# A change to a kernel

A Trainium2 kernel in raw Bass. Each change is traced through the code before it is run; then its result is given, and at the end why.

## The inputs

From the reference program:

~~~python
D_MODEL = 1024
BATCH = 1
SEQ = 128
DEPTH = 2
DEC_BATCH = 1
DEC_SEQ = 256
PAST_LEN = 128
GRID_W = 64
N_EVEN = (DEPTH + 1) // 2
N_ODD = DEPTH // 2
CONV_DIM = 512
CONV_K = 3
POOL_WINDOWS = (2, 4, 8, 16)
N_POOL = 4
POOL_DIM = 512
POOL_GROUP = POOL_DIM // N_POOL
EVEN_IN = 3 * CONV_DIM + POOL_DIM
EVEN_MIX = CONV_DIM + POOL_DIM
N_HEADS = 8
QK_NOPE = 128
QK_ROPE = 64
QK_HEAD = QK_NOPE + QK_ROPE
V_DIM = 128
Q_RANK = 384
KV_RANK = 256
ROPE_THETA = 10000.0
Q_BLOCK = 128
FNET_GROUPS = 4
FNET_GROUP_DIM = 64
FNET_DIM = FNET_GROUPS * FNET_GROUP_DIM
ODD_IN = Q_RANK + KV_RANK + QK_ROPE + FNET_DIM
ODD_MIX = N_HEADS * V_DIM + FNET_DIM
D_FF = 2816
N_EXPERTS = 8
TOP_K = 2
D_FF_EXPERT = 1792
ALPHA = (2 * DEPTH) ** 0.25
BETA = (8 * DEPTH) ** -0.25
LN_EPS = 1e-5
RMS_EPS = 1e-6
kernel_name = "hybrid_diffusion_prefix_trunk_step"
~~~

The reference program's inputs, by name, type and shape:

~~~text
x_prompt: float32 [1, 128, 1024]
x_sample: float32 [1, 256, 1024]
cache_ckv: float32 [1, 1, 128, 256]
cache_kpe: float32 [1, 1, 128, 64]
c: float32 [1, 1024]
c_ctx: float32 [1024]
ada_w: float32 [2, 1024, 6144]
ada_b: float32 [2, 6144]
ln_g: float32 [2, 2, 1024]
ln_b: float32 [2, 2, 1024]
ev_w_in: float32 [1, 1024, 2048]
ev_conv_w: float32 [1, 3, 512]
ev_pool_w: float32 [1, 4, 128, 128]
ev_pool_scale: float32 [1, 512]
ev_w_out: float32 [1, 1024, 1024]
ffn_w_gate: float32 [1, 1024, 2816]
ffn_w_up: float32 [1, 1024, 2816]
ffn_w_down: float32 [1, 2816, 1024]
od_w_in: float32 [1, 1024, 960]
od_q_norm: float32 [1, 384]
od_kv_norm: float32 [1, 256]
od_w_q_b: float32 [1, 384, 1536]
od_w_kv_b: float32 [1, 256, 2048]
od_fnet_w: float32 [1, 256, 256]
od_w_out: float32 [1, 1280, 1024]
moe_router: float32 [1, 1024, 8]
moe_w_gate: float32 [1, 8, 1024, 1792]
moe_w_up: float32 [1, 8, 1024, 1792]
moe_w_down: float32 [1, 8, 1792, 1024]
~~~

## The kernel

This version passes the check below. Parts that the changes do not touch are left out, as marked.

~~~python
from contextlib import ExitStack
import numpy as np
import concourse.bass as bass
from concourse import mybir
F32 = mybir.dt.float32
F32R = mybir.dt.float32r
I32 = mybir.dt.int32
ALU = mybir.AluOpType
ACT = mybir.ActivationFunctionType
AX = mybir.AxisListType
P = 128
D = 1024
KD = D // P
SEQ, DEC, PAST = 128, 256, 128
TOK = SEQ + DEC
NG = TOK // P
# ... lines 17 to 28 left out
NE = 8
# ... lines 30 to 40 left out
CODES = 3 * NE
# ... lines 42 to 49 left out
def base_constants():
    n = np.arange(P)
    row = lambda v: np.tile(np.asarray(v, np.float32)[None, :], (P, 1))
    cand = [(e, r) for e in range(NE) for r in (1, 2)]
    return columns([
        ("ident", np.eye(P)),
        ("iota", row(n)),
        ("before", (n[:, None] < n[None, :]).astype(np.float32)),
        ("ones", np.ones((P, P))),
        ("expert", row(np.tile(np.arange(NE), NG))),
        ("item", row(np.arange(TABLE))),
        ("cand_code", row([e + NE * r for e, r in cand])),
        ("cand_expert", row([e for e, _ in cand])),
        ("base", row([j if j < NE else 0 for j in range(TABLE)])),
        ("eps", row([LN_EPS])),
    ])
def odd_constants():
# ... lines 67 to 81 left out
    return columns([
        ("cos", np.tile(np.cos(ang).T, (2, 1))),
        ("sin", np.tile(np.sin(ang).T, (2, 1))),
# ... lines 85 to 88 left out
def pool_counts():
    out = np.zeros((NPOOL, TOK), np.float32)
# ... lines 91 to 114 left out
        before = self.used[slot]
# ... lines 116 to 125 left out
def plan():
    r = Ring()
    for p in range(NPANEL):
        r.unit(("ada", p), p % 4, 1)
# ... lines 130 to 133 left out
    for n, at in ((8, 2), (9, 3), (10, 1), (11, 2)):
        r.unit(("ada", n), at, 1)
    before_ff = list(r.used)
    for name, at in ((("ada", 12), 1), (("odin", 0), 2), (("odin", 1), 3), (("ada", 13), 0)):
# ... lines 138 to 141 left out
    for name, at in ((("odout", 0), 1), (("odout", 1), 2), (("ada", 15), 3), (("ada", 14), 1)):
# ... lines 143 to 149 left out
def build(nc, x_prompt, x_sample, cache_ckv, cache_kpe, c, c_ctx, ada_w, ada_b, ln_g, ln_b, ev_w_in, ev_conv_w,
# ... lines 151 to 154 left out
    with ctx:
# ... lines 156 to 165 left out
        X = sb("x", [P, NG, D])
        HT = sb("ht", [P, KD, TOK])
        GB = sb("gate_rows", [P, 2, D])
        LG = sb("ln_gain", [P, D])
        LB = sb("ln_bias", [P, D])
        T = sb("temp", [P, D])
        CST = sb("constants", [P, BASE_ROWS.shape[1]])
        MT = sb("mod_cols", [P, DEPTH, 6 * KD, 2])
        ROWS = sb("rows", [NROWS, P])
        BROWS = sb("mod_bias_rows", [DEPTH * 6 * KD, P])
        COLS = sb("cols", [P, NROWS])
        BCOLS = sb("mod_bias", [P, DEPTH * 6 * KD])
# ... lines 178 to 183 stand in the diff
        SCR = sb("scratch", [P, SCRATCH])
        scratch_at = nc.sbuf_base - 4 * SCRATCH
        PS = ctx.enter_context(nc.psum_tensor("ps", [P, 8, 512], F32))
        def cst(name, rows=P):
            at, n = BASE[name]
            return CST[0:rows, at:at + n]
        ident = cst("ident")
        def carve(*parts):
            at, out = 0, []
            for n in parts:
                out.append(SCR[:, at:at + n])
                at += n
# ... lines 196 to 198 left out
        UX, UB, Z, UP, ICNT, SA, SBB, CV, MIX, PW = carve(
            4 * TOK, 4 * TOK, 4 * ZW, 4 * UW, 4 * TOK, UW, UW, ZW, 8 * TOK, 4 * P)
# ... lines 201 to 206 left out
        SIL, HF = carve(TOK, TOK)
        HFS = nc.alloc_sbuf_tensor_at("sb_split_hidden", [P, 2, 2, TOK], F32R, offset=scratch_at + 4 * 1024)
        HX = AS[:, :].rearrange("p (s k n) -> p s k n", s=2, k=KD)
        (U, KDUP, CK, QHT, CKT, KPT, OC, FNW, GT, AT) = carve(
            NG * ODD_IN, 4 * P, KVR, 3 * TOK, 2 * 512, 512, ODD_ROWS.shape[1], 2 * FD, 2 * TOK, 4992)
# ... lines 212 to 215 left out
        FT = r4(AT[:, 1536:1536 + 2 * TOK], 2)
        cut = np.cumsum([0, 2 * TOK, TOK, 256, 1024, 1024, 2 * TOK, 2 * TOK])
# ... lines 218 to 220 left out
        dft = lambda name: DC[:, DFT[name][0]:DFT[name][0] + DFT[name][1]]
        (HK, YACC, PM, PG, ESIL, EH, POSA, GA, MS) = carve(
            NG * D, NG * D, TOK, TOK, UCOL, UCOL, CODES * NG, CODES * NG, 900)
        HK, YACC, PM, PG = (r4(a, n) for a, n in ((HK, NG), (YACC, NG), (PM, NG), (PG, NG)))
        XES = AS[:, 0:2 * D].rearrange("p (s n) -> p s n", s=2)
        EHS = AS[:, 2 * D:2 * D + 2 * UCOL].rearrange("p (s n) -> p s n", s=2)
        YS = AS[:, 2 * D + 2 * UCOL:4 * D + 2 * UCOL].rearrange("p (s n) -> p s n", s=2)
        PT = AS[:, 4 * D + 2 * UCOL:4 * D + 2 * UCOL + TOK]
        landed = [sem(f"landed{s}") for s in range(4)]
        used = [sem(f"used{s}") for s in range(4)]
        names = """cst_in rows_in x_in stored lnp_in pw_in icnt_in oddc_in cache_in kvn_in
            fnw_in rout_in out_done kv_out rows_t cols_ready sc_ready mm_a mm_b st_a st_b cols_t cols_done mt_ready
# ... lines 233 to 239 stand in the diff
        s = {n: sem(n) for n in names}
        (cst_in, rows_in, x_in, stored, lnp_in, pw_in, icnt_in, oddc_in, cache_in, kvn_in,
         fnw_in, rout_in, out_done, kv_out, rows_t, cols_ready, sc_ready, mm_a, mm_b, st_a, st_b, cols_t, cols_done, mt_ready,
# ... lines 243 to 249 stand in the diff
        raw_in = [sem(f"raw_in{r}") for r in range(RING)]
        ring, ring_before_ff, pair_base = plan()
        FF_ITERS = (UNITS_FF - 1) // 2
        pieces = Pieces()
        FF_FIRST = [pieces.take(2) for _ in range(4)] + [pieces.take(1)]
        ff_n, ff_landed = pieces.n, list(pieces.landed)
        FF_UNIT_LANDED = [32 if (r - ff_n) % RING < 4 else 16 for r in range(RING)]
        pieces.skip(RING * (UNITS_FF - 1), [(UNITS_FF - 1) * v for v in FF_UNIT_LANDED])
        FF_LAST = pieces.take(1)
        E_FIRST = [pieces.take(2) for _ in range(4)]
        e_n, e_landed = pieces.n, list(pieces.landed)
        E_UNIT_LANDED = [32 if (r - e_n) % RING < 4 else 16 for r in range(RING)]
# ... lines 262 to 281 left out
        def more_items(eng):
            eng.wait_ge(tab_ready, 1)
            return eng.value_load(TAB[0:1, 0:1], min_val=NE - 1, max_val=TABLE - 4)
# ... lines 285 to 287 left out
        def _(sp):
# ... lines 289 to 299 left out
            def raw_free(n, more=0):
                if isinstance(n, int) and n < RING:
                    return
                sp.wait_ge(lo_done, n - (RING - 1) + more)
            def gate_up_piece(piece, gate, up, more=0):
                n, at, _ = piece
                raw_free(n, more)
# ... lines 307 to 317 left out
            def ff_gate_up(piece, u, c):
                cols = bass.ds(u * UCOL, UCOL)
                gate_up_piece(piece, fg[:, 2 * c:2 * c + 2, cols], fu[:, 2 * c:2 * c + 2, cols], more=int(c == 0))
            def ff_down(piece, u, b):
                down_piece(piece, fd[:, bass.ds(u, 1), b, :])
            def moe_gate_up(piece, e, u, c, more=0):
                one, rows, cols = bass.ds(e, 1), slice(2 * c * P, (2 * c + 2) * P), slice(u * UCOL, (u + 1) * UCOL)
                gate_up_piece(piece, moe_w_gate[0, one, rows, cols].rearrange("e (k p) n -> p (e k) n", p=P),
                              moe_w_up[0, one, rows, cols].rearrange("e (k p) n -> p (e k) n", p=P), more)
# ... lines 327 to 329 left out
            def moe_item(i, e, e_next):
                for u in range(UNITS_E):
                    for c in range(4):
                        last = u == UNITS_E - 1
                        moe_gate_up(e_piece(i * UNITS_E + u, c), e_next if last else e, 0 if last else u + 1, c,
                                    more=int((u, c) == (0, 3)))
                    for b in range(2):
                        moe_down(e_piece(i * UNITS_E + u, 4 + b), e, 2 * u + b)
            def ada(n):
                l, p = divmod(n, NPANEL)
                load(("ada", n), ada_w[l, :, p * PANEL:(p + 1) * PANEL])
            sp.dma_start(CST[:, :], base_rows).then_inc(cst_in, 16)
            sp.wait_ge(rows_in, 128)
            for n in range(NPANEL):
                ada(n)
# ... lines 345 to 351 left out
            for n in (8, 9):
                ada(n)
# ... lines 354 to 356 left out
            for n in (10, 11):
                ada(n)
# ... lines 359 to 367 left out
            ada(12)
            for t in range(2):
                load(("odin", t), od_w_in[0, :, t * 480:(t + 1) * 480])
            ada(13)
# ... lines 372 to 389 left out
            for c in range(4):
                moe_gate_up(E_FIRST[c], 0, 0, c)
            ada(15)
            ada(14)
            moe_item(0, 0, 1)
            more = more_items(sp)
            with sp.Fori(0, more) as j:
                e = sp.value_load(TAB[0:1, bass.ds(j + 2 + TABLE, 1)], min_val=0, max_val=NE - 1)
                e_next = sp.value_load(TAB[0:1, bass.ds(j + 3 + TABLE, 1)], min_val=0, max_val=NE - 1)
# ... lines 399 to 406 left out
        def _(pool):
            ch = Chain(pool, pool_chain)
            def store_gate(n):
                l, j = divmod(n, 2)
                pool.wait_ge(gates_out, n + 1)
# ... lines 412 to 432 left out
            pool.dma_start(ROUT[:, :, :], moe_router[0].rearrange("(k p) e -> p k e", p=P)).then_inc(rout_in, 16)
# ... lines 434 to 482 left out
        def _(act):
# ... lines 484 to 500 left out
            def modulate(st):
                l, j = divmod(st, 2)
                act.wait_ge(mt_ready, st) if st else act.wait_ge(cols_done, MIXER_PANELS)
                for q in (0, 1, 2, 3, 5):
# ... lines 505 to 507 left out
                    for b in range(4):
                        k = half * 4 + b
                        last = nc.scalar.activation(HT[:, k, g * P:(g + 1) * P], PS[:, q, b * P:(b + 1) * P], ACT.Identity,
# ... lines 511 to 514 left out
            for t in range(12):
                act.wait_ge(u_ps, t + 1)
                if t >= 4:
                    dst = (UX, UB)[t // 4 - 1]
                    nc.scalar.copy(dst[:, t % 4, :], PS[:, t % 4, 0:TOK]).then_inc(u_act, 1)
                else:
                    act.wait_ge(z_pad, 2)
                    for tok, at, n in SEGU:
                        last = nc.scalar.copy(UP[:, t % 4, at:at + n], PS[:, t % 4, tok:tok + n])
                    last.then_inc(u_act, 1)
            for g in range(NPOOL):
                act.wait_ge(pm_ps, g + 1)
                nc.scalar.activation(MIX[:, 4 + g, :], PS[:, 6 + g % 2, 0:TOK], ACT.Identity,
# ... lines 528 to 530 left out
            def high(piece, used_up):
# ... lines 532 to 535 left out
                nc.scalar.copy(WS[:, at, 0, :], RAW[:, at, :]).then_inc(hi_done, 1)
            def ff_hidden(f, b):
                act.wait_ge(g_ps, f + 1)
                nc.scalar.activation(SIL, PS[:, 6, 0:TOK], ACT.Silu).then_inc(sil, 1)
                act.wait_ge(ff_h, f + 1)
                nc.scalar.copy(HFS[:, b, 0, :], HF).then_inc(fh_hi, 1)
            act.wait_ge(ht_d, 2)
            act.wait_ge(ht_a, 10)
            for k in range(KD):
                if k == 0:
                    act.wait_ge(used[3], ring_before_ff[3])
                nc.scalar.copy(HX[:, 0, k, :], HT[:, k, :]).then_inc(hx_hi, 1)
# ... lines 548 to 562 left out
            for q in range(2 * NG):
                h, g = divmod(q, NG)
                act.wait_ge(odi_ps, q + 1)
                nc.scalar.copy(U[:, g, h * 480:(h + 1) * 480], PS[:, q, 0:480]).then_inc(odu, 1)
            act.wait_ge(odu, 2 * NG)
            for g in range(NG):
                for b, (lo, n) in enumerate(((0, QR), (QR, KVR))):
                    last = nc.scalar.activation(T[:, b * 512:b * 512 + n], U[:, g, lo:lo + n], ACT.Square,
# ... lines 571 to 577 left out
            for q in range(6):
                act.wait_ge(odt_ps, q + 1)
                if q < 3:
                    ins = nc.scalar.activation(QHT[:, q, :], PS[:, q, 0:TOK], ACT.Identity, scale=COLS[:, 16 + q:17 + q])
                elif q < 5:
                    ins = nc.scalar.copy(CKT[:, q - 3, :], PS[:, q, :])
                else:
                    ins = nc.scalar.copy(KPT, PS[:, q, :])
                ins.then_inc(odt_a, 1)
            act.wait_ge(o_ready, 1)
            with act.Fori(0, NH // 2) as i:
                for q in range(3):
                    act.wait_ge(pj_ps, i * 7 + q + 1)
                    nc.scalar.copy(QN[:, q, :] if q < 2 else QP, PS[:, q, 0:TOK]).then_inc(pj_a, 1)
                for cc in range(NC6 + 2):
                    if cc < NC6:
                        n = P * (keys(COMBOS[cc][1])[1] - keys(COMBOS[cc][1])[0])
                        act.wait_ge(nmax, i * NC6 + cc + 1)
                        if cc >= 2:
                            act.wait_ge(pt_ps, i * NC6 + cc - 1)
                        nc.scalar.activation(PB[:, cc % 2, 0:n], PS[:, cc % 2, 0:n], ACT.Exp, scale=SCALE,
                                             bias=SM[:, 104 + cc % 2:105 + cc % 2],
                                             accum_out=SM[:, 106 + cc % 2:107 + cc % 2]).then_inc(e_done, 1)
                    if cc >= 2:
                        b = cc - 2
                        n = P * (keys(COMBOS[b][1])[1] - keys(COMBOS[b][1])[0])
                        act.wait_ge(pt_ps, i * NC6 + b + 1)
# ... lines 605 to 610 stand in the diff
                act.wait_ge(hkt_ps, q + 1)
                nc.scalar.copy(HK[:, g, half * 512:(half + 1) * 512], PS[:, 1 + q, :]).then_inc(hk, 1)
            act.wait_ge(d_ready, 1)
            nc.scalar.activation(MS[:, 3:6], MS[:, 0:3], ACT.Exp).then_inc(ex_ready, 1)
            def dispatched(i):
                act.wait_ge(disp_ps, i + 1)
                nc.scalar.copy(XES[:, 0, :], PS[:, 4:6, :].rearrange("p a n -> p (a n)")).then_inc(xe_hi, 1)
            def y_out(i):
                act.wait_ge(yd, i)
                nc.scalar.copy(YS[:, 0, :], PS[:, 2:4, :].rearrange("p a n -> p (a n)")).then_inc(ysb, 1)
            def item(i, first):
                for u in range(UNITS_E):
                    v = i * UNITS_E + u
                    act.wait_ge(gu_ps, v + 1)
                    nc.scalar.activation(ESIL, PS[:, 0, 0:UCOL], ACT.Silu).then_inc(esil, 1)
                    if u == UNITS_E - 1:
                        dispatched(i + 1)
                    for c in range(2):
                        high(e_piece(v, c), e_used(v, c))
                    if u == 0 and not first:
                        y_out(i)
                    act.wait_ge(t_ps, v + 1)
# ... lines 633 to 645 stand in the diff
            y_out(more + 1)
            sqrt_ln(11)
        @block.vector
        def _(dve):
            ch = Chain(dve, dve_chain)
            V = nc.vector
            for ct in range(4):
                V.memset(Z[:, ct, :], 0.0)
                V.memset(UP[:, ct, :], 0.0).then_inc(z_pad, 1) if ct >= 2 else V.memset(UP[:, ct, :], 0.0)
            dve.wait_ge(z_pad, 2)
            dve.wait_ge(rows_t, 1)
            V.tensor_copy(COLS[:, :], PS[:, 0, 0:NROWS]).then_inc(cols_ready, 1)
            ch(V.tensor_copy(BCOLS[:, :], PS[:, 0, NROWS:NROWS + DEPTH * 6 * KD]))
# ... lines 659 to 663 left out
            def ada(group, between={}):
                def cols(n):
                    l, p = divmod(n, NPANEL)
                    k = PANEL // P
                    at = l * 6 * KD + p * k
                    dve.wait_ge(cols_t, n + 1)
                    V.tensor_tensor(MT[:, l, p * k:(p + 1) * k, :], PS[:, 7, 384:384 + 2 * k].rearrange("p (k c) -> p k c", c=2),
                                    BCOLS[:, at:at + k].unsqueeze(2).broadcast_to([P, k, 2]), ALU.add).then_inc(cols_done, 1)
                for n in group:
                    if n > group[0]:
                        cols(n - 1)
                    dve.wait_ge(mm_a, n + 1)
                    if n >= 2:
                        dve.wait_ge(cols_t, n - 1)
                    V.tensor_copy(STG[:, n % 2, 0:384], PS[0:2, 6, 0:384]).then_inc(st_a, 1)
                    dve.wait_ge(mm_b, n + 1)
                    V.tensor_copy(STG[:, n % 2, 384:768], PS[0:2, 7, 0:384]).then_inc(st_b, 1)
                    if n in between:
                        between[n]()
                cols(group[-1])
                for n in GATES_AT.get(group[-1], ()):
                    a = slice(2 * (n % 2), 2 * (n % 2) + 2)
                    dve.wait_ge(gates_t, GATES_AT[group[-1]][-1] + 1)
                    if n >= 2:
                        dve.wait_ge(stored, 16 * (n - 1))
                    V.tensor_copy(GS[:, a, :], PS[0:KD, 6, 256 * (n % 2):256 * (n % 2) + 256].rearrange("k (a p) -> k a p", a=2))\
                        .then_inc(gates_out, 1)
                for st in FOLDS_AT.get(group[-1], ()):
                    l, j = divmod(st, 2)
                    dve.wait_ge(cols_done, group[-1] + 1)
                    lg, lb = (COLS[:, at + (st - 1) * KD:at + st * KD].unsqueeze(2).broadcast_to([P, KD, 2]) for at in (35, 67))
                    shift, scale = (MT[:, l, (3 * j + i) * KD:(3 * j + i + 1) * KD, :] for i in range(2))
                    tmp = T[:, 0:2 * KD].rearrange("p (k c) -> p k c", c=2)
                    ch(V.tensor_tensor(tmp, scale, lb, ALU.mult))
                    ch(V.tensor_tensor(shift, shift, tmp, ALU.add))
                    V.tensor_tensor(scale, scale, lg, ALU.mult).then_inc(mt_ready, 1)
# ... lines 700 to 707 left out
            def layer_norm(st, n_sd, y_of):
                dve.wait_ge(lnp_in, 48 * (st + 1))
                def residual(g):
# ... lines 711 to 714 left out
                    ch(V.tensor_tensor(T[:, :], y, GB[:, min(g, 1), :], ALU.mult))
                    ch(V.scalar_tensor_tensor(x, x, ALPHA, T[:, :], ALU.mult, ALU.add))
# ... lines 717 to 740 left out
            def modulate(st):
# ... lines 742 to 744 left out
                for k in range(4):
                    last = V.tensor_scalar(HT[:, k, 2 * P:3 * P], PS[:, 4, k * P:(k + 1) * P],
# ... lines 747 to 749 left out
            ada(range(NPANEL), {3: lambda: modulate(0)})
# ... lines 751 to 769 left out
            def split_h():
                for k in range(KD):
                    dve.wait_ge(hx_hi, k + 1)
                    V.tensor_tensor(HX[:, 1, k, :], HT[:, k, :], HX[:, 0, k, :].bitcast(F32), ALU.subtract).then_inc(hx_lo, 1)
            ada(range(8, 12), {8: lambda: modulate(1), 10: split_h})
            def low(piece):
                n, at, _ = piece
                dve.wait_ge(hi_done, n + 1)
                V.tensor_tensor(WS[:, at, 1, :], RAW[:, at, :], WS[:, at, 0, :].bitcast(F32), ALU.subtract)\
                    .then_inc(lo_done, 1)
            def ff_hidden(f, b):
# ... lines 781 to 784 left out
                V.tensor_tensor(HF, SIL, PS[:, 7, 0:TOK], ALU.mult).then_inc(ff_h, 1)
                dve.wait_ge(fh_hi, f + 1)
                V.tensor_tensor(HFS[:, b, 1, :], HF, HFS[:, b, 0, :].bitcast(F32), ALU.subtract).then_inc(fh_lo, 1)
            for c in range(5):
                low(FF_FIRST[c])
            ff_hidden(0, 0)
            ff_hidden(1, 1)
            with dve.Fori(0, FF_ITERS) as i:
                for b in range(2):
                    for c in range(RING):
                        low(ff_piece(i * 2 + b, c))
                    ff_hidden(i * 4 + (2 + 2 * b), 0)
                    ff_hidden(i * 4 + (3 + 2 * b), 1)
            low(FF_LAST)
            layer_norm(1, 4, y_psum(1))
            modulate(2)
            ada([12])
# ... lines 802 to 804 left out
            for g in range(NG):
                for b in range(FG):
                    at = 6 * (g * FG + b)
                    ch(V.bn_stats(T[:, at:at + 6], U[:, g, f0 + b * FGD:f0 + (b + 1) * FGD]))
                    ch(V.bn_aggr(T[:, 100 + at:102 + at], T[:, at:at + 6]))
            ch(V.tensor_scalar(SM[:, 64:67], SM[:, 40:43], 1.0 / QR, RMS_EPS, ALU.mult, ALU.add))
            ch(V.tensor_scalar(SM[:, 67:70], SM[:, 43:46], 1.0 / KVR, RMS_EPS, ALU.mult, ALU.add))
            V.tensor_scalar(SM[:, 70:82], T[:, 101:101 + 72:6], LN_EPS, None, ALU.add).then_inc(var_ready, 1)
# ... lines 813 to 822 left out
            for g in range(NG):
                for b in range(FG):
                    j = g * FG + b
                    part = U[:, g, f0 + b * FGD:f0 + (b + 1) * FGD]
                    last = V.tensor_scalar(part, part, T[:, 100 + 6 * j:101 + 6 * j], SM[:, 88 + j:89 + j],
                                           ALU.subtract, ALU.mult)
            last.then_inc(odn, 1)
            ada([13])
            def rope(x, ps, signal):
                ch(V.tensor_tensor(T[:, 512:768], x, odc("cos"), ALU.mult))
                ch(V.tensor_tensor(T[:, 768:1024], ps, odc("sin"), ALU.mult))
                V.tensor_tensor(x, T[:, 512:768], T[:, 768:1024], ALU.add).then_inc(signal, 1)
# ... lines 835 to 843 left out
            for j in range(2):
                dve.wait_ge(f2_ps, j + 1)
                V.tensor_copy(FT[:, j, :], PS[:, 4 + j, 0:TOK]).then_inc(ft, 1)
            for j in range(2):
                dve.wait_ge(f3_ps, j + 1)
                V.tensor_copy(GT[:, j, :], PS[:, j, 0:TOK]).then_inc(gt if j == 0 else o_ready, 1)
            per = 2 + NC6 * 2
            base = ch.n
            with dve.Fori(0, NH // 2) as i:
# ... lines 853 to 860 left out
                for cc in range(NC6 + 4):
# ... lines 862 to 869 left out
                        n = P * (keys(COMBOS[b][1])[1] - keys(COMBOS[b][1])[0])
                        den = SM[:, 106 + b % 2:107 + b % 2]
                        dve.wait_ge(e_done, i * NC6 + b + 1)
                        ch(V.reciprocal(SM[:, 110 + b % 2:111 + b % 2], den))
                        V.tensor_scalar(PB[:, b % 2, 0:n], PB[:, b % 2, 0:n], SM[:, 110 + b % 2:111 + b % 2], None,
                                        ALU.mult).then_inc(p_ready, 1)
                    if cc >= 4:
                        b = cc - 4
                        h, qt = COMBOS[b]
                        dve.wait_ge(o_ps, i * NC6 + b + 1)
                        V.tensor_copy(HT[:, bass.ds(i * 2 + h, 1), qt * P:(qt + 1) * P],
                                      PS[:, 4 + b % 2:5 + b % 2, 0:P]).then_inc(o_ready, 1)
            ch.n = base + per * (NH // 2)
# ... lines 883 to 888 stand in the diff
            L, EQ, VI, K1, K2, L2, G, G2, M, PMX = (take() for _ in range(10))
            small = MS[:, 270:300]
            m1, m2, im, w1, w2 = (small[:, 3 * j:3 * j + 3] for j in range(5))
# ... lines 892 to 898 stand in the diff
                ch(V.scalar_tensor_tensor(VI, EQ, -100.0, eidx, ALU.mult, ALU.add))
                ch(V.tensor_reduce(im, VI, AX.X, ALU.min))
                ch(V.tensor_tensor(k, VI, b3(im), ALU.is_equal))
            best(L, m1, K1)
            ch(V.scalar_tensor_tensor(L2, K1, -1e30, L, ALU.mult, ALU.add))
            best(L2, m2, K2)
            V.tensor_tensor(M, K1, K2, ALU.add).then_inc(m_ready, 1)
            V.tensor_tensor(MS[:, 0:3], m2, m1, ALU.subtract).then_inc(d_ready, 1)
            V.memset(YACC.rearrange("p a n -> p (a n)"), 0.0).then_inc(cb_done, 1)
            dve.wait_ge(ex_ready, 1)
            ch(V.tensor_scalar(w1, MS[:, 3:6], 1.0, None, ALU.add))
            ch(V.reciprocal(w1, w1))
            ch(V.tensor_tensor(w2, MS[:, 3:6], w1, ALU.mult))
# ... lines 912 to 918 stand in the diff
            posa = POSA.rearrange("p (r e g) -> p r e g", r=3, e=NE)
            ga = GA.rearrange("p (r e g) -> p r e g", r=3, e=NE)
            for r in range(3):
# ... lines 922 to 927 stand in the diff
            for r in range(2):
                ch(V.tensor_scalar(EX.rearrange("o (e r) -> o e r", r=2)[:, :, r], PS[0:1, 0, 24:32], float(P * (r + 1)), None,
                                   ALU.is_gt))
            ch(V.tensor_tensor_scan(PF, cst("ones", 1)[:, 0:16], EX, 0.0, ALU.mult, ALU.add))
            ch(V.scalar_tensor_tensor(IX, PF, float(NE), EX, ALU.add, ALU.mult))
            ch(V.tensor_scalar(IX, IX, -1.0, None, ALU.add))
            cb = CB.rearrange("o (j c) -> o j c", j=TABLE)
            jc = [1, TABLE, 16]
            ch(V.tensor_scalar(TF[:, 0:1], PF[:, 15:16], float(NE - 1), None, ALU.add))
            for b, name in enumerate(("cand_code", "cand_expert")):
                part = TF[:, 1 + TABLE * b:1 + TABLE * (b + 1)]
                ch(V.tensor_tensor(cb, cand("item").unsqueeze(2).broadcast_to(jc), IX.unsqueeze(1).broadcast_to(jc),
                                   ALU.is_equal))
                ch(V.tensor_tensor(cb, cb, cand(name).unsqueeze(1).broadcast_to(jc), ALU.mult))
# ... lines 942 to 948 stand in the diff
                                      min_val=0, max_val=CODES - 1)
                for g in range(NG):
                    at = bass.ds(code * NG + g, 1)
                    last = V.tensor_scalar(dst[:, g, :], cst("iota"), POSA[:, at], None, ALU.is_equal)
                last.then_inc(signal, 1)
                return code
            def turned(i):
                dve.wait_ge(ptt_ps, i)
                V.tensor_copy(PT[:, :], PS[:, 6, 0:TOK]).then_inc(pt_sb, 1)
                dve.wait_ge(ysb, i)
                V.tensor_tensor(YS[:, 1, :], PS[:, 2:4, :].rearrange("p a n -> p (a n)"), YS[:, 0, :].bitcast(F32),
                                ALU.subtract).then_inc(y_lo, 1)
# ... lines 961 to 970 left out
            def item(i, first, j=0):
                dve.wait_ge(disp_ps, i + 1)
                one_hot(PM, i + 1, mp_ready)
                code = None if first else one_hot(PG, j, pg_ready)
                for u in range(UNITS_E):
# ... lines 976 to 979 left out
                        dispatched(i + 1)
                    for c in range(2):
                        low(e_piece(v, c))
                    if u == 0 and not first:
                        turned(i)
                    dve.wait_ge(eht_hi, v + 1)
                    V.tensor_tensor(EHS[:, 1, :], PS[:, 1, 0:UCOL], EHS[:, 0, :].bitcast(F32), ALU.subtract)\
                        .then_inc(eht_lo, 1)
                    for c in range(2, RING):
                        low(e_piece(v, c))
                    if u in (1, 2, 3) and not first:
                        if u == 1:
# ... lines 992 to 1000 stand in the diff
                item(j + 1, False, j)
            code = one_hot(PG, more, pg_ready)
            turned(more + 1)
            dve.wait_ge(cb_done, more * 2 * NG + 1)
            for q in range(2 * NG):
                combined(more, q, code)
            dve.wait_ge(cb_done, more * 2 * NG + (2 * NG + 1))
            layer_norm(3, 11, lambda g: YACC[:, g, :])
        @block.tensor
        def _(pe):
            mm, tr = nc.tensor.matmul, nc.tensor.transpose
            pe.wait_ge(cst_in, 16)
            pe.wait_ge(rows_in, 128)
            nb = DEPTH * 6 * KD
            tr(PS[:, 0, NROWS:NROWS + nb], BROWS[:, :], ident[0:nb, 0:nb])
            tr(PS[:, 0, 0:NROWS], ROWS[:, :], ident[0:NROWS, 0:NROWS]).then_inc(rows_t, 1)
            def ada(group, after=None, between={}):
                def turn(n):
                    pe.wait_ge(st_a, n + 1)
                    pe.wait_ge(st_b, n + 1)
                    for k in range(PANEL // P):
                        last = tr(PS[:, 7, 384 + 2 * k:386 + 2 * k], STG[:, n % 2, k * P:(k + 1) * P], ident[0:2, 0:2])
                        if k == 0:
                            release(last, ("ada", n))
                    last.then_inc(cols_t, 1)
                for n in group:
                    w = slot(("ada", n)).rearrange("p (k n) -> p k n", k=KD)
                    wait_unit(pe, ("ada", n))
                    if n:
                        pe.wait_ge(st_a, n)
                    for h in range(2):
                        if h and n > group[0]:
                            pe.wait_ge(cols_done, n)
                        for k in range(KD):
                            if (h, k) == (0, 4) and n > group[0]:
                                turn(n - 1)
                            last = mm(PS[0:2, 6 + h, 0:384], SC[:, k, :], w[:, k, h * 384:(h + 1) * 384],
                                      start=(k == 0), stop=(k == KD - 1))
                            if (n, h, k) == (group[0], 0, 0) and after:
                                release(last, after)
                        last.then_inc((mm_a, mm_b)[h], 1)
                    if n in between:
                        between[n]()
                turn(group[-1])
                pe.wait_ge(cols_done, group[-1] + 1)
                for n in GATES_AT.get(group[-1], ()):
                    l, j = divmod(n, 2)
                    for cond in range(2):
                        at = (2 * j + cond) * P
                        last = tr(PS[0:KD, 6, at:at + P], MT[:, l, (3 * j + 2) * KD:(3 * j + 3) * KD, cond], ident)
                    last.then_inc(gates_t, 1)
            def release(ins, name):
                ins.then_inc(used[ring.units[name][0]], 1)
            def x_turned(st, after=None):
                for q in range(2 * NG):
# ... lines 1056 to 1058 left out
                    for b in range(4):
                        k = half * 4 + b
                        last = tr(PS[:, q, b * P:(b + 1) * P], X[:, g, k * P:(k + 1) * P], ident)
# ... lines 1062 to 1068 left out
            ada(range(NPANEL), between={3: lambda: x_turned(0)})
            h_ready(0)
            for t in range(16):
# ... lines 1072 to 1076 left out
                for k in range(KD):
                    last = mm(PS[:, t % 4, 0:TOK], w[:, k, (t % 4) * P:(t % 4 + 1) * P], HT[:, k, :],
# ... lines 1079 to 1082 left out
                if t == 11:
                    pe.wait_ge(pw_in, 16)
                    for g in range(NPOOL):
# ... lines 1086 to 1088 left out
                        mm(PS[:, 6 + g % 2, 0:TOK], PW[:, g, :], PP[:, g, :], start=True, stop=True).then_inc(pm_ps, 1)
            def project_out(units, per, lhs, ready, after=None):
                n = len(units) * per
                for k in range(n):
# ... lines 1093 to 1096 left out
                    for g in range(NG):
                        for h in range(2):
                            last = mm(PS[:, 2 * g + h, :], lhs(k)[:, g * P:(g + 1) * P], w[:, k % per, h * 512:(h + 1) * 512],
# ... lines 1100 to 1113 left out
            ada(range(8, 12), ("evout", 1), {8: lambda: x_turned(1)})
            h_ready(1)
            def product(out, left, right, start, stop):
                (lh, ll), (rh, rl) = left, right
                first = mm(out, lh, rh, start=start, stop=False)
                mm(out, lh, rl, start=False, stop=False)
                return first, mm(out, ll, rh, start=False, stop=stop)
# ... lines 1121 to 1127 left out
            def ff_gate_up(f, b, four):
                if not (isinstance(f, int) and f == 0):
                    pe.wait_ge(ff_h, f)
                for j, sig in enumerate((g_ps, up_ps)):
                    for k in range(KD):
# ... lines 1133 to 1137 left out
                        _, last = product(PS[:, 6 + j, 0:TOK], gate_up_w(four[k // 2], k, cols), halves(HX, k),
# ... lines 1139 to 1155 left out
            pe.wait_ge(gates_out, 3)
# ... lines 1157 to 1169 left out
            ada([12])
            h_ready(2)
            for q in range(2 * NG):
# ... lines 1173 to 1176 left out
                for k in range(KD):
                    last = mm(PS[:, q, 0:480], HT[:, k, g * P:(g + 1) * P], w[:, k, :], start=(k == 0), stop=(k == KD - 1))
# ... lines 1179 to 1181 left out
            def latents_turned():
                pe.wait_ge(odu, 2 * NG)
                pe.wait_ge(odn, 1)
                for q in range(3):
                    for g in range(NG):
                        last = tr(PS[:, q, g * P:(g + 1) * P], U[:, g, q * P:(q + 1) * P], ident)
# ... lines 1188 to 1190 left out
                for q in range(2):
                    for kg in range(4):
                        src = CK[:, q * P:(q + 1) * P] if kg == 1 else U[:, max(kg - 1, 0), QR + q * P:QR + (q + 1) * P]
                        last = tr(PS[:, 3 + q, kg * P:(kg + 1) * P], src, ident)
                    last.then_inc(odt_ps, 1)
                pe.wait_ge(kd_ready, 1)
                for kg in range(4):
                    last = tr(PS[:, 5, kg * P:(kg + 1) * P], KDUP[:, kg, :], ident)
                last.then_inc(odt_ps, 1)
            ada([13], ("odin", 1), {13: latents_turned})
            pe.wait_ge(oddc_in, 32)
            pe.wait_ge(odt_a, 6)
            mm(PS[:, 6, 0:DEC], odc("rot"), KPT[:, 2 * P:4 * P], start=True, stop=True).then_inc(rot_ps, 1)
# ... lines 1204 to 1206 left out
            for j in range(2):
                cols = slice(f0 + j * P, f0 + (j + 1) * P)
                mm(PS[:, 2 * j, 0:256], U[:, 0, cols], dft("prompt"), start=True, stop=True).then_inc(f1_ps, 1)
                for k in range(2):
                    last = mm(PS[:, 2 * j + 1, :], U[:, 1 + k, cols], dl[:, k, :], start=(k == 0), stop=(k == 1))
                last.then_inc(f1_ps, 1)
            for j in range(2):
                pe.wait_ge(fa, 2 * j + 2)
                for lo, n, a in ((0, SEQ, 0), (SEQ, DEC, 256)):
                    mm(PS[:, 4 + j, lo:lo + n], odc("chan_cos"), FA[:, j, a:a + n], start=True, stop=False)
                    last = mm(PS[:, 4 + j, lo:lo + n], odc("chan_nsin"), FA[:, j, a + n:a + 2 * n], start=False, stop=True)
# ... lines 1218 to 1220 left out
            for j in range(2):
                for k in range(2):
                    last = mm(PS[:, j, 0:TOK], FNW[:, k, j * P:(j + 1) * P], FT[:, k, :], start=(k == 0), stop=(k == 1))
# ... lines 1224 to 1229 left out
            with pe.Fori(0, NH // 2) as i:
                pe.wait_ge(landed[3], i * 16 * PAIR_DMAS + (pair_base[0][3] + 16 * PAIR_DMAS))
                pe.wait_ge(o_ready, i * NC6 + 1)
                for h in range(2):
                    for k in range(3):
                        last = mm(PS[:, h, 0:TOK], wq[:, k, h, :], QHT[:, k, :], start=(k == 0), stop=(k == 2))
                    last.then_inc(pj_ps, 1)
                for k in range(3):
                    last = mm(PS[:, 2, 0:TOK], wp[:, k, :], QHT[:, k, :], start=(k == 0), stop=(k == 2))
                last.then_inc(pj_ps, 1)
                for h in range(2):
                    for k in range(2):
                        last = mm(PS[:, 3 + h, :], wk[:, k, h, :], CKT[:, k, :], start=(k == 0), stop=(k == 1))
                    last.then_inc(pj_ps, 1)
                for kg in range(4):
                    for k in range(2):
                        last = mm(PS[:, 5 + kg // 2, (kg % 2) * 256:(kg % 2 + 1) * 256], CKT[:, k, kg * P:(kg + 1) * P],
# ... lines 1247 to 1250 left out
                mm(PS[:, 7, 0:DEC], odc("rot"), QP[:, P:3 * P], start=True, stop=True).then_inc(qrot_ps, 1)
                pe.wait_ge(pj_d, i * 4 + 4)
                pe.wait_ge(qp_ready, i + 1)
                for cc in range(NC6 + 3):
                    if cc < NC6:
# ... lines 1256 to 1259 left out
                        first = mm(PS[:, cc % 2, 0:hi - lo], QN[:, h, qt * P:(qt + 1) * P], KT[:, h, lo:hi],
# ... lines 1261 to 1263 left out
                        mm(PS[:, cc % 2, 0:hi - lo], QP[h * ROPE:(h + 1) * ROPE, qt * P:(qt + 1) * P],
                           KPT[h * ROPE:(h + 1) * ROPE, lo:hi], start=False, stop=True).then_inc(s_ps, 1)
                    if 2 <= cc < NC6 + 2:
# ... lines 1267 to 1269 left out
                        for j in range(hi - lo):
                            last = tr(PS[:, 2 + b % 2, j * P:(j + 1) * P], PB[:, b % 2, j * P:(j + 1) * P], ident)
                        last.then_inc(pt_ps, 1)
                    if cc >= 3:
                        b = cc - 3
                        h, qt = COMBOS[b]
                        lo, hi = keys(qt)
                        pe.wait_ge(pt_ready, i * NC6 + b + 1)
                        if b >= 2:
                            pe.wait_ge(o_ready, i * NC6 + b)
                        for j in range(hi - lo):
                            last = mm(PS[:, 4 + b % 2, 0:P], VV[:, lo + j, h * P:(h + 1) * P], PTB[:, b % 2, j * P:(j + 1) * P],
                                      start=(j == 0), stop=(j == hi - lo - 1))
                        last.then_inc(o_ps, 1)
            def attn_ready(k):
                if k == 0:
                    pe.wait_ge(o_ready, NC6 * NH // 2 + 1)
# ... lines 1287 to 1306 stand in the diff
                for b in range(min(g + 1, NG)):
                    m = cst("before") if b == g else cst("ones")
                    last = mm(PS[:, 0, g * NE:(g + 1) * NE], m, mask[:, b, :], start=(b == 0), stop=(b == min(g, NG - 1)))
# ... lines 1310 to 1316 stand in the diff
                    pe.wait_ge(xe_done, i)
                for k in range(KD):
                    for g in range(NG):
                        last = mm(PS[:, 4 + k // 4, (k % 4) * P:(k % 4 + 1) * P], HK[:, g, k * P:(k + 1) * P], PM[:, g, :],
                                  start=(g == 0), stop=(g == NG - 1))
                last.then_inc(disp_ps, 1)
            def gate_up(i, u):
                if not (isinstance(i, int) and i == 0 and u == 0):
                    pe.wait_ge(eh, i * UNITS_E + u)
                for k in range(KD):
                    if isinstance(i, int) and i == 0 and u == 0:
                        piece = E_FIRST[k // 2]
                    else:
# ... lines 1330 to 1353 left out
            def turn_selection(i):
                pe.wait_ge(pg_ready, i)
                for g in range(NG):
                    last = tr(PS[:, 6, g * P:(g + 1) * P], PG[:, g, :], ident)
# ... lines 1358 to 1360 left out
            def combine(i, j, chunks):
# ... lines 1362 to 1364 left out
                for q in chunks:
# ... lines 1366 to 1368 left out
                    for part in range(2):
                        last = mm(PS[:, 6 + q % 2, :], PT[:, g * P:(g + 1) * P], YS[:, part, half * 512:(half + 1) * 512],
                                  start=(part == 0), stop=(part == 1))
                    last.then_inc(cb_ps, 1)
            def item(i, first, j=0):
                for u in range(UNITS_E):
# ... lines 1375 to 1378 left out
                        down(j, UNITS_E - 1)
                        pe.wait_ge(cb_done, j * 2 * NG + 1)
                        turn_selection(i)
                    if u > 0:
                        down(i, u - 1)
                    if u in (1, 2, 3) and not first:
                        combine(i, j, (2 * u - 2, 2 * u - 1))
                    if u == 2:
                        dispatch(i + 1)
                    pe.wait_ge(eh, i * UNITS_E + u + 1)
                    for b in range(2):
                        last = tr(PS[:, 1, b * P:(b + 1) * P], EH[:, b * P:(b + 1) * P], ident)
                        if first and (u, b) == (0, 0):
# ... lines 1392 to 1397 stand in the diff
            down(more, UNITS_E - 1, after=False)
            pe.wait_ge(cb_done, more * 2 * NG + 1)
            turn_selection(more + 1)
            combine(more + 1, more, range(2 * NG))
_INS = ["x_prompt", "x_sample", "cache_ckv", "cache_kpe", "c", "c_ctx", "ada_w", "ada_b", "ln_g", "ln_b", "ev_w_in",
        "ev_conv_w", "ev_pool_w", "ev_pool_scale", "ev_w_out", "ffn_w_gate", "ffn_w_up", "ffn_w_down", "od_w_in",
        "od_q_norm", "od_kv_norm", "od_w_q_b", "od_w_kv_b", "od_fnet_w", "od_w_out", "moe_router", "moe_w_gate",
        "moe_w_up", "moe_w_down"]
_OUTS = [(1, SEQ, D), (1, DEC, D), (1, 1, SEQ, KVR), (1, 1, SEQ, ROPE)]
def kernel(**inputs):
    import concourse.bacc as _bacc
    from concourse.bass_utils import run_bass_kernel_spmd as _run
    nc = _bacc.Bacc("TRN2", target_bir_lowering=False, num_devices=1)
# ... lines 1411 to 1421 left out
~~~

## The check

Each version is built for the chip and then run in the instruction-level simulator with its race detector on. The run must end, and the outputs must be finite and agree with the reference within bounds. A version can fail by a data race, a semaphore race, a deadlock, NaN or inf, wrong values, a read of memory that it has not written, or a refusal by the build. The simulator fills memory that was never written with NaN and refuses most reads of bytes that still belong to an earlier tile.

## Change 1, to the kernel above

~~~diff
--- before.py
+++ after.py
@@ -178,6 +178,7 @@
         SC = sb("silu_cond", [P, KD, 2])
         STG = sb("mod_stage", [2, 2, PANEL])
         GS = sb("gate_stage", [KD, 4, P])
+        LT = T[0:NE, 0:TOK]
         ROUT = sb("router", [P, KD, NE])
         SM = sb("small", [P, 160])
         TAB = sb("item_table", [1, 1 + 2 * TABLE], I32)
@@ -233,7 +234,7 @@
             xt_t ht_a ht_d u_ps u_act u_dve z_pad mix_conv pp_ready pm_ps mix_pool y_ps var_ready sd_ready ln_x
             g_ps up_ps sil ff_h odi_ps odu ssq odn kd_ready odt_ps odt_a rot_ps kpt_ready f1_ps fa f2_ps ft
             f3_ps gt pj_ps pj_a pj_d qrot_ps qp_ready s_ps nmax e_done p_ready pt_ps pt_ready o_ps o_ready
-            lg_ps hkt_ps hk d_ready ex_ready m_ready pos_ps tab_ready pos_ready
+            lgt_ps lgt_sb lg_ps hkt_ps hk d_ready ex_ready m_ready pos_ps tab_ready pos_ready
             gu_ps esil eh t_ps yd ysb y_lo x_last pg_ready ptt_ps pt_sb cb_ps cb_done mp_ready disp_ps xe_done
             gates_t gates_out x_full hi_done lo_done w_used hx_hi hx_lo fh_hi fh_lo xe_hi eht_hi eht_lo
             dve_chain act_chain pool_chain""".split()
@@ -243,7 +244,7 @@
          xt_t, ht_a, ht_d, u_ps, u_act, u_dve, z_pad, mix_conv, pp_ready, pm_ps, mix_pool, y_ps, var_ready, sd_ready,
          ln_x, g_ps, up_ps, sil, ff_h, odi_ps, odu, ssq, odn, kd_ready, odt_ps, odt_a, rot_ps, kpt_ready,
          f1_ps, fa, f2_ps, ft, f3_ps, gt, pj_ps, pj_a, pj_d, qrot_ps, qp_ready, s_ps, nmax, e_done, p_ready, pt_ps,
-         pt_ready, o_ps, o_ready, lg_ps, hkt_ps, hk, d_ready, ex_ready, m_ready, pos_ps, tab_ready, pos_ready,
+         pt_ready, o_ps, o_ready, lgt_ps, lgt_sb, lg_ps, hkt_ps, hk, d_ready, ex_ready, m_ready, pos_ps, tab_ready, pos_ready,
          gu_ps, esil, eh, t_ps, yd, ysb, y_lo, x_last, pg_ready, ptt_ps, pt_sb, cb_ps, cb_done, mp_ready, disp_ps,
          xe_done, gates_t, gates_out, x_full, hi_done, lo_done, w_used, hx_hi, hx_lo, fh_hi, fh_lo, xe_hi, eht_hi, eht_lo,
          dve_chain, act_chain, pool_chain) = (s[n] for n in names)
@@ -605,6 +606,8 @@
                         nc.scalar.copy(PTB[:, b % 2, 0:n], PS[:, 2 + b % 2, 0:n]).then_inc(pt_ready, 1)
             sqrt_ln(8)
             modulate(3)
+            act.wait_ge(lgt_ps, 1)
+            nc.scalar.copy(LT, PS[0:NE, 0, 0:TOK]).then_inc(lgt_sb, 1)
             act.wait_ge(kv_out, 32)
             for q in range(2 * NG):
                 g, half = divmod(q, 2)
@@ -633,13 +636,13 @@
                     nc.scalar.copy(EHS[:, 0, :], PS[:, 1, 0:UCOL]).then_inc(eht_hi, 1)
                     for c in range(2, RING):
                         high(e_piece(v, c), e_used(v, c))
-            more = more_items(act)
             for at in (1, 2):
                 act.wait_ge(used[at], ring.used[at])
             for c in range(4):
                 high(E_FIRST[c], None)
             act.wait_ge(used[3], ring.used[3])
             dispatched(0)
+            more = more_items(act)
             item(0, True)
             with act.Fori(0, more) as j:
                 item(j + 1, False)
@@ -883,6 +886,7 @@
             layer_norm(2, 8, y_psum(2))
             ada([14])
             modulate(3)
+            ada([15])
             b3 = lambda a: a.unsqueeze(2).broadcast_to([P, NG, NE])
             cut = iter(range(8, 900, 24))
             take = lambda: MS[:, next(cut) + 4:][:, 0:24].rearrange("p (g e) -> p g e", g=NG)
@@ -892,7 +896,7 @@
             eidx = cst("expert").rearrange("p (g e) -> p g e", g=NG)
             dve.wait_ge(lg_ps, 1)
             dve.wait_ge(kv_out, 32)
-            ch(V.tensor_copy(L, PS[:, 0, 0:24].rearrange("p (g e) -> p g e", g=NG)))
+            ch(V.tensor_copy(L, PS[:, 0, TOK:TOK + 24].rearrange("p (g e) -> p g e", g=NG)))
             def best(src, m, k):
                 ch(V.tensor_reduce(m, src, AX.X, ALU.max))
                 ch(V.tensor_tensor(EQ, src, b3(m), ALU.is_equal))
@@ -912,7 +916,8 @@
             ch(V.tensor_tensor(G, K1, b3(w1), ALU.mult))
             ch(V.tensor_tensor(G2, K2, b3(w2), ALU.mult))
             ch(V.tensor_tensor(G, G, G2, ALU.add))
-            ada([15])
+            for c in range(4):
+                low(E_FIRST[c])
             dve.wait_ge(m_ready, 1)
             dve.wait_ge(pos_ps, 1)
             ch(V.scalar_tensor_tensor(PMX, PS[:, 0, 0:24].rearrange("p (g e) -> p g e", g=NG), 1.0, M, ALU.add, ALU.mult))
@@ -922,6 +927,10 @@
                 V.tensor_scalar(posa[:, r].rearrange("p e g -> p g e"), PMX, -1.0 - P * r, None, ALU.add)
                 last = V.tensor_copy(ga[:, r].rearrange("p e g -> p g e"), G)
             last.then_inc(pos_ready, 1)
+            dve.wait_ge(pos_ready, 1)
+            for g in range(NG):
+                last = V.tensor_scalar(PM[:, g, :], cst("iota"), POSA[:, g:g + 1], None, ALU.is_equal)
+            last.then_inc(mp_ready, 1)
             row = lambda at, n: MS[0:1, at:at + n]
             EX, PF, IX, CB, TF = row(320, 16), row(336, 16), row(352, 16), row(370, 256), row(640, 33)
             cand = lambda name: cst(name, 1)
@@ -942,7 +951,6 @@
                 ch(V.tensor_reduce(part, cb, AX.X, ALU.add))
                 ch(V.tensor_tensor(part, part, cand("base"), ALU.add))
             V.tensor_copy(TAB[:, :], TF).then_inc(tab_ready, 1)
-            dve.wait_ge(pos_ready, 1)
             more = more_items(dve)
             def one_hot(dst, i, signal):
                 code = dve.value_load(TAB[0:1, bass.ds(i + 1, 1)] if not isinstance(i, int) else TAB[0:1, i + 1:i + 2],
@@ -992,9 +1000,6 @@
                             dve.wait_ge(cb_done, j * 2 * NG + 1)
                         for q in (2 * u - 2, 2 * u - 1):
                             combined(j, q, code)
-            one_hot(PM, 0, mp_ready)
-            for c in range(4):
-                low(E_FIRST[c])
             dispatched(0)
             item(0, True)
             with dve.Fori(0, more) as j:
@@ -1287,20 +1292,22 @@
                     pe.wait_ge(gt, 1)
             project_out([("odout", 0), ("odout", 1)], 5, lambda k: HT[:, k, :] if k < 8 else GT[:, k - 8, :], attn_ready)
             ada([14], ("odout", 1), {14: lambda: x_turned(3)})
+            ada([15])
             h_ready(3)
             pe.wait_ge(rout_in, 16)
-            for g in range(NG):
-                for k in range(KD):
-                    last = mm(PS[:, 0, g * NE:(g + 1) * NE], HT[:, k, g * P:(g + 1) * P], ROUT[:, k, :],
-                              start=(k == 0), stop=(k == KD - 1))
-            last.then_inc(lg_ps, 1)
+            for k in range(KD):
+                last = mm(PS[0:NE, 0, 0:TOK], ROUT[:, k, :], HT[:, k, :], start=(k == 0), stop=(k == KD - 1))
+            last.then_inc(lgt_ps, 1)
             for q in range(2 * NG):
+                if q == 1:
+                    pe.wait_ge(lgt_sb, 1)
+                    for g in range(NG):
+                        last = tr(PS[:, 0, TOK + g * NE:TOK + (g + 1) * NE], LT[:, g * P:(g + 1) * P], ident[0:NE, 0:NE])
+                    last.then_inc(lg_ps, 1)
                 g, half = divmod(q, 2)
                 for b in range(4):
                     last = tr(PS[:, 1 + q, b * P:(b + 1) * P], HT[:, half * 4 + b, g * P:(g + 1) * P], ident)
                 last.then_inc(hkt_ps, 1)
-            pe.wait_ge(hk, 2 * NG)
-            ada([15])
             pe.wait_ge(m_ready, 1)
             mask = MS[:, 8 + 4 + 8 * 24:8 + 4 + 9 * 24].rearrange("p (g e) -> p g e", g=NG)
             for g in range(NG + 1):
@@ -1310,7 +1317,6 @@
             last.then_inc(pos_ps, 1)
             pe.wait_ge(gates_out, 4)
             pe.wait_ge(pos_ready, 1)
-            more = more_items(pe)
             def dispatch(i):
                 pe.wait_ge(mp_ready, i + 1)
                 if not (isinstance(i, int) and i == 0):
@@ -1392,6 +1398,7 @@
                             last.then_inc(w_used, 1)
                     last.then_inc(t_ps, 1)
             dispatch(0)
+            more = more_items(pe)
             item(0, True)
             with pe.Fori(0, more) as j:
                 item(j + 1, False, j)
~~~

### Trace

1. The diff, hunk by hunk.
 - `LT = T[0:NE, 0:TOK]`: a view of `T`, 8 partitions, 384 columns.
 - Two name lists gain `lgt_ps`, `lgt_sb` in the same position.
 - ACT: after `modulate(3)` it waits `lgt_ps` and copies `PS[0:NE, 0, 0:TOK]` to `LT`.
 - ACT: `more_items` moves behind `high(E_FIRST)` and `dispatched(0)`.
 - DVE: `ada([15])` moves to just behind `modulate(3)`; `L` comes from bank 0, columns 384 to 407; `low(E_FIRST)` stands where `ada([15])` stood.
 - DVE: the `pos_ready` wait moves up, and `PM` for item 0 is built inline with `mp_ready`; the later `one_hot(PM, 0, ...)` and the `low` loop go.
 - PE: `ada([15])` (banks 6, 7) moves ahead of `h_ready(3)`; the router product is turned round; three transposes into bank 0 enter at `q == 1`; `pe.wait_ge(hk, 2 * NG)` goes; `more_items` moves behind `dispatch(0)`.

2. `LT` bytes. Can ACT's write to `T` meet a DVE use of `T`? The fold for st=3 needs shift and scale columns 24 to 39 of layer 1. Panels hold 6 columns, so these are panels 4 to 6, n = 12 to 14, and that use of `T` precedes `mt_ready`. PE reaches the router product only behind `pe.wait_ge(cols_done, group[-1] + 1)`, that is 16, signalled by DVE after that fold. ACT then waits `lgt_ps`. The three transposes reading `LT` precede `lg_ps`, and the next printed use of `T` on DVE is `layer_norm(3, ...)`, far later. Ordered.

3. Router operands. `ROUT[:, k, :]` is [128, 8] and `HT[:, k, :]` is [128, 384], giving [8, 384], inside one bank: 384 of 512 columns. The transposes take [8, 128] with an 8x8 identity into [128, 8] at 384, 392, 400; the last column is 407. `L` reads `TOK:TOK + 24`, the same 24 columns in the same g-major order. Values agree with the old layout.

4. Bank 0 in time. PE writes logits; ACT reads them; PE waits `lgt_sb` 1 at q = 1 before writing columns 384 on; DVE reads after `lg_ps`. PE returns to bank 0 for positions after `m_ready`, which follows the chained copy into `L`. At q = 0 PE writes bank 1, at q = 1 bank 2, so bank 0 has one user at a time here.

5. `ada([15])` earlier, by waits. DVE order is `ada([14])`, `modulate(3)`, `ada([15])`; PE order is `ada([14])` with `x_turned(3)` between, then `ada([15])`. PE's `pe.wait_ge(st_a, n)` asks 15, given in group 14. SP issues `ada(15)` before `ada(14)` and before `moe_item`, so the weights do not depend on the later `lo_done`. No cycle appears.

6. `ada([15])` earlier, by banks. The gate of layer 1, j=1 needs columns 40 to 47, panels 6 and 7, so it becomes complete at n = 15; `pe.wait_ge(gates_out, 4)` behind the old position agrees. PE therefore ends group 15 with `tr(PS[0:KD, 6, at:at + P], ...)` at `at` = 256 and 384, then `gates_t`. DVE waits `gates_t`, then `stored` 32, and copies `PS[0:KD, 6, 256:512]` to `GS[:, 2:4, :]`, signalling `gates_out` 4.

7. Who writes bank 6 next? The loop `for q in range(2 * NG)` writes `PS[:, 1 + q, b * P:(b + 1) * P]`. For q = 0 that is bank 1, for q = 2 bank 3, and for q = 5 bank 6, columns 0 to 511, on all 128 partitions. That covers the gate bytes exactly. In the old order this loop and `pe.wait_ge(hk, 2 * NG)` came before `ada([15])`; now it comes after.

8. Does anything order DVE's gate copy ahead of the q = 5 transposes? PE's waits between them are: `h_ready(3)`, `rout_in` 16, and `lgt_sb` 1. `lgt_sb` comes from ACT, which waited on `modulate(3)` inputs and `lgt_ps`, a PE signal. The body of `h_ready` is left out; the DVE `modulate(3)` it pairs with runs before DVE's `ada([15])`, so a signal from it says nothing of the gate copy. `cols_done` 16 is incremented in `cols(group[-1])`, before the gate copy on DVE. The one wait that names the copy, `pe.wait_ge(gates_out, 4)`, stands after `pos_ps`, behind the q loop. `m_ready` and `lg_ps` do not help either, being later on PE or signalled by PE.

9. The consequence: DVE's read of bank 6, partitions 0 to 7, and PE's write of the same bytes are unordered. The copy also waits `stored` 32, a DMA completion. The Trainium skill's PSUM page says a TensorE write and a VectorE read of one bank and quadrant at once raise a collision, and that the guard must be a semaphore; engines otherwise run independently. In a typical timing the copy finishes early, yet nothing enforces it.

10. The removed `hk` wait. `dispatch(0)` reads `HK` and writes banks 4 and 5, which ACT copies at q = 3 and 4. PE waits `mp_ready` 1, given by DVE after `ex_ready`, which ACT gives after its HK copies; DVE also waits `hi_done` of later ACT copies. ACT's queue is strict FIFO by the skill's TensorE page, so the path is present, though it rests on completion of earlier ACT work.

11. `PM` for item 0. `base` for item 0 is 0 and extra candidates have `IX` at 8 or more, or -1, so the code is 0 and `POSA[:, g:g+1]` equals the old index `code * NG + g`. The `pos_ready` wait precedes the read. `mp_ready` still counts 1 before `dispatch(0)`.

12. `low(E_FIRST)`: DVE waits `hi_done`; ACT issues those `high` calls after `d_ready` and `used` 1, 2, released by PE before or in `ada([14])`. ACT does not wait for DVE after that point, so no circular wait. Moving `more_items` on PE and ACT only delays the `tab_ready` wait past work that does not use `more`.

13. Weighing: routing values, operands and waits hold on the printed lines. The single fault is bank 6: the q = 5 HT transposes against the unread gate rows. It is missing order, present on every schedule for a happens-before check, so the race detector is expected to report it; the residue of doubt is the left-out `h_ready` body and the easy timing margin.

Verdict before the run: it fails with a data race (chance of passing: 12 in 100).

### Result

The version failed with a data race.

~~~text
PsumBankConflict: PSUM bank conflict (core 0): PE WRITE(ps) and the earlier DVE READ(ps) both use PSUM bank 6, partitions 0-31, and nothing orders them: the earlier instruction is DVE instruction #554 and engine PE is only synchronized with DVE instructions through #553.
Prior Instruction I-2946 : DVE TensorCopy wait:S[stored]>=32 out=[dt.float32@sb_gate_stage_set+256:[[512, 8], [1, 256]]] in=[dt.float32@ps_set+3328:[[4096, 8], [1, 256]]]  update:S[gates_out]++1
Current Instruction I-5320 :  PE Matmult out=[dt.float32@ps_set+3072:[[4096, 128], [1, 128]]] in=[dt.float32@sb_constants_set:[[601, 128], [1, 128]], dt.float32@sb_ht_set+1792:[[3072, 128], [1, 128]]] start_tensor_calc=True stop_tensor_calc=True is_transpose=True tile_size=(128, 128) tile_position=(0, 0) 
~~~

## Trying a fix

Steps 6 to 8 found this: DVE #554 is the `GS` copy from bank 6, PE's I-5320 is the q = 5 transpose, and #553 is covered. PE needs `gates_out` 4 before q = 5; moving the existing wait there supplies it. No other printed bank-6 write needs it.

~~~diff
--- before.py
+++ after.py
@@ -1305,4 +1305,6 @@
                         last = tr(PS[:, 0, TOK + g * NE:TOK + (g + 1) * NE], LT[:, g * P:(g + 1) * P], ident[0:NE, 0:NE])
                     last.then_inc(lg_ps, 1)
+                if q == 5:
+                    pe.wait_ge(gates_out, 4)
                 g, half = divmod(q, 2)
                 for b in range(4):
@@ -1316,5 +1318,4 @@
                     last = mm(PS[:, 0, g * NE:(g + 1) * NE], m, mask[:, b, :], start=(b == 0), stop=(b == min(g, NG - 1)))
             last.then_inc(pos_ps, 1)
-            pe.wait_ge(gates_out, 4)
             pe.wait_ge(pos_ready, 1)
             def dispatch(i):
~~~

The fourth `gates_out` follows the `GS` copy, so the moved wait orders that read before bank 6 is overwritten. DVE reaches the copy through `gates_t`, already signalled by PE, and `stored` 32 from earlier gates, so no cycle appears on printed lines. Counts and memory are unchanged. The remaining risk is a hidden fault after this point, mainly around the removed `hk` wait or the early `mp_ready`; `tab_ready` still protects bank 0 before item 0. Chance of passing: 85 in 100.

The patched version passed the check.

The run confirms both edits together: the bank 6 conflict is gone and the check found no second fault; the patched version was not run on a chip. The patch cures the fault by real order, with a wait that already stood in the program. It gives up the overlap of the q = 5 transposes with the gate copy and keeps the rest of the change.

## Why change 1 failed

The rule that decides the case, in the message and on the Trainium skill's PSUM page, is order by bank and 32-partition quadrant, so disjoint columns count. Before the change the transposes ran first, then `pe.wait_ge(hk, 2 * NG)`, then `ada([15])`, and `gates_out` 4 preceded later bank 6 work. The change put `ada([15])` ahead of the transposes and left the `gates_out` wait behind them. By that page an overlap on a chip raises a collision and can give the reader wrong data.

The trace in hindsight. The verdict before the run was right. Steps 6 to 8 decided it.

Step 7 is false in "covers the gate bytes exactly": the write spans 512 columns on 128 partitions, the gates 256 columns on 8. Step 9's "PE's write of the same bytes" holds for b = 2, 3 but not for the reported pair: that transpose writes columns 0 to 127, while the copy reads 256 to 511.

Step 9's "In a typical timing the copy finishes early" was a guess; no run measured it. Step 8 left the `h_ready` body open; the message closes it, since PE was synchronized with DVE only through the instruction before the copy. The patched version's pass supports the conclusions of steps 10 to 12 in the simulator, including the removed `hk` wait.

Step 12's "ACT does not wait for DVE after that point" is false as written: `more_items(act)` later waits `tab_ready`, which DVE gives. The argument needs only that no such wait stands ahead of the four `high(E_FIRST[c], None)` calls, and none is printed between them and the `d_ready` wait.

To carry over. When a block that ends in another engine's PSUM read moves ahead of a loop that walks the banks, find the trip that reaches the same bank and quadrant, and check that the writer first waits for something ordered after that read, such as the read's own semaphore; a wait on an earlier instruction of the reading engine is not enough.
